# A change to a kernel

A Trainium2 kernel in raw Bass. Each change is traced through the code before it is run; then its result is given, and at the end why.

## The inputs

From the reference program:

~~~python
D_MODEL = 1024
BATCH = 1
SEQ = 512
DEPTH = 1
DEC_BATCH = 8
DEC_SEQ = 16
PAST_LEN = 256
CHUNK = 64
EPS = 1e-6
ROPE_BASE = 10000.0
RET_HEADS = 8
RET_DK = 64
RET_DV = 64
MLA_HEADS = 8
MLA_NOPE = 64
MLA_ROPE = 32
MLA_V = 64
MLA_Q_RANK = 256
MLA_KV_RANK = 256
Q_BLOCK = 128
RET_QK_W = RET_HEADS * RET_DK
RET_V_W = RET_HEADS * RET_DV
MLA_OUT_W = MLA_HEADS * MLA_V
MIX_W = RET_V_W + MLA_OUT_W
IN_COLS = 2 * RET_QK_W + 2 * RET_V_W + MLA_Q_RANK + MLA_KV_RANK + MLA_ROPE
PEER_HEADS = 8
PEER_N_KEYS = 128
PEER_N_EXPERTS = PEER_N_KEYS * PEER_N_KEYS
PEER_DK = 256
PEER_TOPK = 16
PEER_BLOCK = 256
kernel_name = 'hybrid_retention_mla_peer_stream'
_drawn_inputs = setup_inputs
def setup_inputs(seed: int = 0) -> dict:
    key = jax.random.key(seed)
    ks = jax.random.split(key, 20)
    f32 = jnp.float32
    def nrm(k, shape, scale):
        return jax.random.normal(k, shape, f32) * scale
    def gain(k, shape):
        return 1.0 + 0.02 * jax.random.normal(k, shape, f32)
    return {
        'x_prompt': nrm(ks[0], (BATCH, SEQ, D_MODEL), 1.0),
        'x_sample': nrm(ks[1], (DEC_BATCH, DEC_SEQ, D_MODEL), 1.0),
        'cache_mla_ckv': nrm(ks[2], (DEPTH, DEC_BATCH, PAST_LEN, MLA_KV_RANK), 1.0),
        'cache_mla_krope': nrm(ks[3], (DEPTH, DEC_BATCH, PAST_LEN, MLA_ROPE), 1.0),
        'state_retention': nrm(ks[4], (DEPTH, DEC_BATCH, RET_HEADS, RET_DK, RET_DV), 0.5),
        'ln1_w': gain(ks[5], (DEPTH, D_MODEL)),
        'w_in': nrm(ks[6], (DEPTH, D_MODEL, IN_COLS), D_MODEL ** -0.5),
        'ret_gn_w': gain(ks[7], (DEPTH, RET_V_W)),
        'mla_q_norm_w': gain(ks[8], (DEPTH, MLA_Q_RANK)),
        'mla_w_uq': nrm(ks[9], (DEPTH, MLA_Q_RANK, MLA_HEADS, MLA_NOPE + MLA_ROPE), MLA_Q_RANK ** -0.5),
        'mla_kv_norm_w': gain(ks[10], (DEPTH, MLA_KV_RANK)),
        'mla_w_uk': nrm(ks[11], (DEPTH, MLA_KV_RANK, MLA_HEADS, MLA_NOPE), MLA_KV_RANK ** -0.5),
        'mla_w_uv': nrm(ks[12], (DEPTH, MLA_KV_RANK, MLA_HEADS, MLA_V), MLA_KV_RANK ** -0.5),
        'w_o': nrm(ks[13], (DEPTH, MIX_W, D_MODEL), MIX_W ** -0.5),
        'ln2_w': gain(ks[14], (DEPTH, D_MODEL)),
        'peer_w_q': nrm(ks[15], (DEPTH, D_MODEL, PEER_HEADS * PEER_DK), D_MODEL ** -0.5),
        'peer_sub_keys': nrm(ks[16], (DEPTH, PEER_HEADS, 2, PEER_N_KEYS, PEER_DK // 2), (PEER_DK // 2) ** -0.5),
        'peer_u': nrm(ks[17], (DEPTH, PEER_N_EXPERTS, D_MODEL), D_MODEL ** -0.5),
        'peer_v': nrm(ks[18], (DEPTH, PEER_N_EXPERTS, D_MODEL), PEER_HEADS ** -0.5),
        'lnf_w': gain(ks[19], (D_MODEL,)),
    }
def setup_inputs(seed=0):
    import zlib
    import numpy as np
    out = dict(_drawn_inputs(seed))
    spreads = {}
    factors = {'ret_gn_w': 13.089,
     'mla_q_norm_w': 7.588,
     'mla_kv_norm_w': 2.736,
     'lnf_w': 22.76,
     'ln2_w': 13.378}
    for name, (base, spread) in spreads.items():
        noise = np.random.default_rng([zlib.crc32(name.encode()), seed]).standard_normal(out[name].shape)
        drawn = base * np.exp(spread * noise) if base else spread * noise
        out[name] = jnp.asarray(drawn.astype(out[name].dtype))
    for name, factor in factors.items():
        out[name] = (out[name] * factor).astype(out[name].dtype)
    return out
~~~

## The kernel

This version passes the check below. Parts that the changes do not touch are left out, as marked.

~~~python
from contextlib import ExitStack
import numpy as np
import concourse.bass as bass
from concourse import mybir
F32 = mybir.dt.float32
U32 = mybir.dt.uint32
ALU = mybir.AluOpType
ACT = mybir.ActivationFunctionType
AX_X = mybir.AxisListType.X
P = 128
D_MODEL = 1024
SEQ = 512
# ... lines 13 to 17 left out
HEADS = 8
HD = 64
ROPE = 32
RANK = 256
QD = HD + ROPE
IN_COLS = 4 * HEADS * HD + 2 * RANK + ROPE
PROMPT_TILES = SEQ // P
TILES = PROMPT_TILES + 1
SAMPLE = PROMPT_TILES
KD = D_MODEL // P
# ... lines 28 to 30 left out
HP = 2 * HEADS
PICKS = HEADS * TOPK
PARTS = 2
# ... lines 34 to 39 stand in the diff
SCALE = float(QD) ** -0.5
OFF_Q, OFF_K, OFF_V, OFF_G = 0, 512, 1024, 1536
# ... lines 42 to 49 stand in the diff
    return ([("rotate", 0, 2.2), ("turn_qk", 0, 1.8), ("ret_scores", 0, 1.1), ("ret_sums", 0, 1.4)] + states
            + [("ret_norm", 0, 1.4), ("silu", 0, 1.2), ("stats", 0, 0.5), ("latents", 0, 0.6)] + second_part
            + [("turn_c", 0, 0.6), ("q_rope", 0, 0.5), ("q_nope", 0, 1.5), ("q_lat", 0, 1.5), ("q_lat", 1, 0.8)]
            + [("attend", i, attend) for i in range(HEADS + 3)]
# ... lines 54 to 82 stand in the diff
def weigh_bank(g):
    return 0 if g % 2 == 0 and g < PARTS * SAMPLE else 1
def fill_at(number):
    g, at = divmod(number - LAG // DOTS, PART_UNITS)
    return g - 1 if at == 0 and 1 <= g <= NGROUPS else None
def finish_at(number):
    t, at = divmod(number - V_AFTER + 1, UNITS)
# ... lines 90 to 123 left out
def build(nc, a, out):
    g_sample = [float(np.exp(v * DEC_SEQ)) for v in log_decay()]
    ctx = ExitStack()
    with ctx:
        def sb(name, shape, dt=F32):
# ... lines 129 to 135 stand in the diff
        wblk = sb("wblk", [P, WB, D_MODEL])
        PJ, MIX, R = 0, 3072, 4096
        work = sb("work", [P, R + 8896])
# ... lines 139 to 155 left out
        ln1 = sb("ln1", [P, KD])
# ... lines 157 to 169 left out
        hbuf = sb("hbuf", [P, 2, D_MODEL])
        xn2 = sb("xn2", [P, D_MODEL])
        ybuf = sb("ybuf", [P, D_MODEL])
# ... lines 173 to 178 left out
        rstd1 = sb("rstd1", [P, TILES])
        stat = sb("stat", [P, 64])
        def wv(lo, n, parts=P, dt=None):
            return work[0:parts, lo:lo + n]
# ... lines 183 to 194 stand in the diff
        mix = wv(MIX, D_MODEL)
        qk = wv(R, 1024)
        rtmp = wv(R + 1024, 1024)
        q_t = three(wv(R + 2048, 1024, HD), HEADS)
# ... lines 199 to 242 left out
        F = [ctx.enter_context(nc.psum_tensor(f"F{i}", [P, 512], F32)) for i in range(4)]
        acc = ctx.enter_context(nc.psum_tensor("acc", [P, D_MODEL], F32))
        xps = ctx.enter_context(nc.psum_tensor("xps", [P, D_MODEL], F32))
        def f4(i, parts=P):
# ... lines 247 to 255 stand in the diff
        st_stored = [sem(f"st_stored{i}") for i in range(2)]
        keys_in = [sem(f"keys_in{i}") for i in range(2)]
        values_in = [sem(f"values_in{i}") for i in range(2)]
        outs_done = sem("outs_done")
        new_ckv_out = sem("new_ckv_out")
# ... lines 261 to 266 stand in the diff
        mm_ss, ev_ss, mm_su, ev_su, vm_ok = sem("mm_ss"), sem("ev_ss"), sem("mm_su"), sem("ev_su"), sem("vm_ok")
        kd_ok, state_ok = sem("kd_ok"), sem("state_ok")
# ... lines 269 to 278 left out
        wblk_used, sum_ok = sem("wblk_used"), sem("sum_ok")
        ms_2, root_2, x2_ok, tr_x2, ev_x2 = sem("ms_2"), sem("root_2"), sem("x2_ok"), sem("tr_x2"), sem("ev_x2")
        ev_pq, mm_ps, ev_ps = sem("ev_pq"), sem("mm_ps"), sem("ev_ps")
        bd_ok, be_ok, picks_ok = sem("bd_ok"), sem("be_ok"), sem("picks_ok")
        eidx_f_ok, tr_idx, idx_ok = sem("eidx_f_ok"), sem("tr_idx"), sem("idx_ok")
        u_in = [sem(f"u_in{i}") for i in range(U_SLOTS)]
        v_in = [sem(f"v_in{i}") for i in range(V_SLOTS)]
        xps_ok, dot_ok, rows_done = sem("xps_ok"), sem("dot_ok"), sem("rows_done")
# ... lines 287 to 304 stand in the diff
            return [(P * j, min(P, nkeys(t) - P * j)) for j in range((nkeys(t) + P - 1) // P)]
# ... lines 306 to 324 stand in the diff
            for dst, name in ((cos32, "cos32"), (sin32, "sin32"), (q_sample, "q_sample")):
                sp.dma_start(dst[:, :, :], a[name]).then_inc(consts_in[1], 16)
            sp.dma_start(w_uq[:, :, :], a["w_uq"].rearrange("(k p) n -> p k n", p=P)).then_inc(small_in, 16)
            sp.dma_start(w_ukt[:, :, :], a["w_ukt"]).then_inc(small_in, 16)
            sp.dma_start(w_uv[:, :, :], a["w_uv"].rearrange("(k p) n -> p k n", p=P)).then_inc(small_in, 16)
            for dst, name in ((ln2, "ln2"), (lnf, "lnf")):
                sp.dma_start(dst[:, :], a[name]).then_inc(gains_in, 16)
            sp.dma_start(subk[:, :, :], a["subk"]).then_inc(gains_in, 16)
            def store_y(t):
                sp.wait_ge(y_done, t + 1)
                dst = out["y_prompt"][P * t:P * t + P, :] if t < SAMPLE else out["y_sample"]
                sp.dma_start(dst, ybuf[:, :]).then_inc(y_out, 16)
            for t in range(TILES):
                if t == SAMPLE:
                    sp.wait_ge(state_ok, SAMPLE)
                    sp.dma_start(out["state_p"], state[:, :, :]).then_inc(outs_done, 16)
                    sp.wait_ge(ev_pv, SAMPLE * HEADS)
# ... lines 342 to 354 left out
                if t < SAMPLE:
                    sp.dma_start(out["ckv_p"][P * t:P * t + P, :], ckv[:, t, :]).then_inc(outs_done, 16)
# ... lines 357 to 359 left out
                dst = out["kr_p"][P * t:P * t + P, :] if t < SAMPLE else out["kr_s"]
# ... lines 361 to 371 stand in the diff
                if t == SAMPLE:
                    sp.wait_ge(new_ckv_out, 16)
                    for b in range(DEC_BATCH + 2):
                        if b < DEC_BATCH:
                            if b >= 2:
                                sp.wait_ge(mm_sc, SAMPLE * HEADS + b - 1)
# ... lines 378 to 380 left out
                        if b >= 2:
                            c = b - 2
                            if c >= 2:
                                sp.wait_ge(mm_pv, SAMPLE * HEADS + c - 1)
                            s = values_in[c % 2]
                            sp.dma_start(ca[c % 2], a["cache"][c].rearrange("(k p) c -> p k c", p=P)
                                         ).then_inc(s, 16)
# ... lines 388 to 402 stand in the diff
            store_y(SAMPLE)
            sp.wait_ge(y_out, 16 * TILES)
            sp.wait_ge(outs_done, 16 * (1 + SAMPLE + TILES))
            for i in range(2):
# ... lines 407 to 423 stand in the diff
                    pool.wait_ge(picks_ok, n // PART_PICKS + 1)
# ... lines 425 to 438 left out
            for n in range(TILES * PICKS + PART_PICKS + LAG):
                if n < TILES * PICKS:
                    gather_u(n)
                if n >= PART_PICKS + LAG:
                    gather_v(n - PART_PICKS - LAG)
# ... lines 444 to 472 stand in the diff
                        last = tr(dst[:, i, :], qk[:, HD * (4 * g + i):HD * (4 * g + i + 1)], ident[:, :])
# ... lines 474 to 512 left out
            def turn_c(t):
                kv_new = ckv[:, t, :] if t < SAMPLE else ckvn_s
                if t == 0:
                    pe.wait_ge(small_in, 16 * 3)
# ... lines 517 to 554 left out
            def scores(t, u):
# ... lines 556 to 561 left out
                dst = F[u % 2]
# ... lines 563 to 616 left out
            def w_o(t, i):
# ... lines 618 to 624 stand in the diff
                                  start=(k == 0), stop=(k == KD - 1), skip_group_check=True)
                    last.then_inc(wblk_used, 1)
# ... lines 627 to 633 left out
            def query(t, i):
# ... lines 635 to 638 left out
                if t >= 1 and i == 2:
                    pe.wait_ge(ev_w, PARTS * (t - 1) + 1)
# ... lines 641 to 647 stand in the diff
                                  start=(k == 0), stop=(k == KD - 1))
                    last.then_inc(wblk_used, 1)
            def key_scores(t, g):
# ... lines 651 to 653 left out
                if g >= 2:
                    pe.wait_ge(ev_ps, 4 * t + g - 1)
                for i in range(4):
                    hp = 4 * g + i
                    last = mm(f4(1 + g % 2)[:, i, :], pq_t[:, hp, :], subk[:, hp, :], start=True, stop=True)
# ... lines 659 to 664 stand in the diff
            def weigh(g):
                pe.wait_ge(wgt_ok, g + 1)
                if g >= PARTS * SAMPLE - 1:
                    pe.wait_ge(idx_ok, 2 * TILES)
# ... lines 669 to 673 left out
                tr(F[weigh_bank(g)][:, 0:P], wgt2, ident[:, :]).then_inc(tr_w, 1)
            def first_sum(t):
                if t >= 1:
                    pe.wait_ge(y_done, t)
                else:
                    pe.wait_ge(ev_in, NIN)
# ... lines 680 to 683 left out
            def add_row(q):
# ... lines 685 to 690 left out
                at = 512 * (i % 4) + ROPE * (i // 4)
                for c in range(2):
                    last = mm(acc[ROPE * (i % 4):ROPE * (i % 4) + ROPE, 512 * c:512 * c + 512],
                              spread_w[:, at:at + ROPE], vrow[q % V_SLOTS][:, 512 * c:512 * c + 512],
                              start=False, stop=False, skip_group_check=True)
                last.then_inc(rows_done, 1)
            def unit(number):
# ... lines 698 to 706 stand in the diff
                for number, (step, i, _) in enumerate(steps_of(t)):
# ... lines 708 to 738 left out
                    elif step == "query":
                        if i < HEADS:
# ... lines 741 to 746 stand in the diff
                        turn_idx(t)
# ... lines 748 to 753 left out
        def _(act):
            copy = nc.scalar.copy
            def token_roots(first, last):
                act.wait_ge(xs_in[first], 16 * (last - first))
                for t in range(first, last):
                    if t >= 1:
                        act.wait_ge(sq_done, t)
                    nc.scalar.activation(sq_junk, xs[t], ACT.Square, accum_out=ssq1[:, t:t + 1]
                                         ).then_inc(sq_done, 1)
                act.wait_ge(ms1, 1 + (first > 0))
# ... lines 764 to 785 stand in the diff
                    copy(dst, f4(g, HD)).then_inc(ev_qk, 1)
                nc.scalar.activation(sgm, pj[:, OFF_G:OFF_G + 512], ACT.Exp, scale=-1.0).then_inc(eg_ok, 1)
            def spread_copy(t, dst, g, src):
# ... lines 789 to 792 left out
            def turn_c(t):
# ... lines 794 to 797 left out
                copy(rt, F[3][0:ROPE, 0:P]).then_inc(ev_c, 1)
# ... lines 799 to 802 left out
            def q_lat(t, k):
                if k == 0:
                    for g, bank in ((0, 3), (1, 0)):
                        act.wait_ge(tr_pe, 2 * t + g + 1)
                        spread_copy(t, qpe_t, g, f4(bank, ROPE)).then_inc(ev_pe, 1)
# ... lines 808 to 830 left out
            def copy_values(t, u):
                act.wait_ge(mm_pv, t * HEADS + u + 1)
                src = F[3][:, 0:256].rearrange("p (k n) -> p k n", k=2)
                if t < SAMPLE:
                    copy(olat[:, :, u, :], src).then_inc(ev_pv, 1)
# ... lines 836 to 840 left out
            def values_up(t):
                act.wait_ge(mm_mo, t + 1)
                copy(mix[:, 512:1024], F[0][:, :]).then_inc(ev_mo, 1)
# ... lines 844 to 847 left out
            def turn_x2(t):
                for g in range(2):
# ... lines 850 to 856 stand in the diff
                copy(sc[:, 4 * g:4 * g + 4, :], f4(1 + g % 2)).then_inc(ev_ps, 1)
            def exp_gates(t, part):
                act.wait_ge(bd_ok, PARTS * t + part + 1)
# ... lines 860 to 868 left out
            def fill(g):
                act.wait_ge(ev_w, g + 1)
                if g == 0:
                    act.wait_ge(spread_zero, 1)
                else:
                    act.wait_ge(rows_done, PAIRS * g)
                for half in range(2):
                    part = slice(HD * half, HD * half + HD)
                    dst = spread_w[part, :].rearrange("p (j x) -> p j x", j=4)[:, :, half:512:34]
                    last = copy(dst, pair_w[part, :].rearrange("p (j m) -> p j m", j=4))
                last.then_inc(spread_ok, 1)
            def finish(t):
# ... lines 881 to 883 left out
                nc.scalar.activation(ybuf[:, :], acc[:, :], ACT.Square, accum_out=stat[:, 36:37]).then_inc(sq_f, 1)
                act.wait_ge(ms_f, t + 1)
                nc.scalar.activation(stat[:, 38:39], stat[:, 37:38], ACT.Sqrt).then_inc(root_f, 1)
            def unit(number):
                if fill_at(number) is not None:
                    fill(fill_at(number))
# ... lines 890 to 899 stand in the diff
                for number, (step, i, _) in enumerate(steps_of(t)):
# ... lines 901 to 927 left out
                        nc.scalar.activation(stat[:, 31:32], stat[:, 30:31], ACT.Sqrt).then_inc(root_2, 1)
# ... lines 929 to 940 stand in the diff
                        weigh(i)
# ... lines 942 to 947 left out
        def _(dve):
# ... lines 949 to 958 left out
            def rotate(dst, src, tmp, cos, sin, heads, half):
# ... lines 960 to 963 left out
                v.tensor_tensor(d[:, :, 0, :], s[:, :, 0, :], c, ALU.mult)
                v.tensor_tensor(m[:, :, 0, :], s[:, :, 1, :], sn, ALU.mult)
                v.tensor_tensor(d[:, :, 1, :], s[:, :, 1, :], c, ALU.mult)
# ... lines 967 to 994 stand in the diff
                kd = k_sample if t == SAMPLE else k_prompt
                v.tensor_tensor(three(kdec, HEADS), three(qk[:, 512:1024], HEADS), row(kd[:, :], HD), ALU.mult
                                ).then_inc(kd_ok, 1)
            def ret_scores(t):
                if t == SAMPLE:
                    dve.wait_ge(dmask_in, 16)
                for g in range(2):
                    dve.wait_ge(mm_s, 2 * t + g + 1)
                    v.tensor_tensor(s_td[g], f4(g), dmask[:, 4 * g:4 * g + 4, :], ALU.mult).then_inc(ev_s, 1)
            def sample_state(h):
# ... lines 1005 to 1010 left out
                v.tensor_tensor(ost[0], f8(h % 2), row(q_sample[:, h, :], HD), ALU.mult).then_inc(ev_ss, 1)
# ... lines 1012 to 1016 left out
                v.scalar_tensor_tensor(st_out[h % 2].rearrange("p b e -> p (b e)"),
                                       st_in[h % 2].rearrange("p b e -> p (b e)"), g_sample[h],
                                       F[3][0:HD, :], ALU.mult, ALU.add).then_inc(ev_su, 1)
            def ret_norm(t):
# ... lines 1021 to 1042 left out
                v.tensor_scalar(var, var, 1.0 / HD, EPS, ALU.mult, ALU.add).then_inc(ms_gn, 1)
            def silu(t):
                if t == 0:
                    dve.wait_ge(consts_in[1], 16 * 11)
# ... lines 1047 to 1054 left out
                v.tensor_tensor(mix[:, 0:512], ret_o, sgm, ALU.mult).then_inc(y_ok, 1)
# ... lines 1056 to 1064 left out
            def latents(t):
# ... lines 1066 to 1070 left out
                v.scalar_tensor_tensor(kv, pj[:, OFF_CKV:OFF_CKV + RANK], stat[:, 19:20], kvw[:, :],
                                       ALU.mult, ALU.mult).then_inc(c_ok, 1)
                rotate(kpe, pj[:, OFF_KPE:OFF_KPE + ROPE], ktmp, cos32[:, t, :], sin32[:, t, :], 1, ROPE // 2
                       ).then_inc(kpe_ok, 1)
            def maxima(t, u):
# ... lines 1076 to 1083 left out
                v.tensor_scalar(stat[:, 24 + u % 2:25 + u % 2], stat[:, 20 + u % 2:21 + u % 2], -SCALE, None,
                                ALU.mult).then_inc(nm_ok, 1)
            def normalise(t, u):
# ... lines 1087 to 1090 left out
                v.tensor_scalar(prob[u % 2][:, 0:nk], prob[u % 2][:, 0:nk], stat[:, 28 + u % 2:29 + u % 2], None,
# ... lines 1092 to 1098 stand in the diff
                link(v.tensor_tensor_reduce(xn2[:, :], h, h, 1.0, 0.0, ALU.mult, ALU.add, stat[:, 30:31]))
                v.tensor_scalar(stat[:, 30:31], stat[:, 30:31], 1.0 / D_MODEL, EPS, ALU.mult, ALU.add
                                ).then_inc(ms_2, 1)
            def norm2(t):
# ... lines 1103 to 1106 left out
                v.scalar_tensor_tensor(xn2[:, :], hbuf[:, t % 2, :], stat[:, 31:32], ln2[:, :],
                                       ALU.mult, ALU.mult).then_inc(x2_ok, 1)
# ... lines 1109 to 1128 left out
            def pairs(part):
# ... lines 1130 to 1133 left out
            def places(t, part):
# ... lines 1135 to 1147 left out
            def gates(t, part):
# ... lines 1149 to 1159 left out
            def best(i):
                top16(range(2 * i, 2 * i + 2), lambda i: candf[:, i % PART, :], bv, bj)
            def turn_idx(t):
                dve.wait_ge(tr_idx, t + 1)
                for half in range(2):
                    part = slice(HD * half, HD * half + HD)
                    src = F[1][part, 0:2 * P].rearrange("p (h j x) -> p h j x", h=PARTS, j=4)[:, :, :, half:ROPE:2]
                    dst = pair_idx[part, t % 2, :].rearrange("p (h m j) -> p h j m", h=PARTS, j=4)
                    v.tensor_copy(dst, src).then_inc(idx_ok, 1)
# ... lines 1169 to 1176 left out
            def first_dot(t):
                if t >= 1:
                    dve.wait_ge(dot_ok, PICKS * t)
                else:
                    dve.wait_ge(ev_in, NIN)
                v.tensor_copy(xps[:, :], xn2[:, :]).then_inc(xps_ok, 1)
# ... lines 1183 to 1188 left out
            def finish(t):
# ... lines 1190 to 1194 left out
                v.scalar_tensor_tensor(ybuf[:, :], acc[:, :], stat[:, 39:40], lnf[:, :],
                                       ALU.mult, ALU.mult).then_inc(y_done, 1)
# ... lines 1197 to 1207 left out
            for t in range(TILES):
# ... lines 1209 to 1216 stand in the diff
                        sample_state(i)
                    elif step == "ret_norm":
# ... lines 1219 to 1234 left out
                    elif step == "residual":
                        residual(t)
# ... lines 1237 to 1242 stand in the diff
                            pairs(0)
                            best(0)
# ... lines 1245 to 1273 left out
def kernel(**inputs):
# ... lines 1275 to 1277 left out
    con = np.ascontiguousarray
# ... lines 1279 to 1281 left out
    x_all = np.concatenate([x["x_prompt"][0], x["x_sample"].reshape(P, D_MODEL)], axis=0)
    cache = x["cache_mla_ckv"][0]
    arrays.update(
# ... lines 1285 to 1291 stand in the diff
        w_ukt=con(x["mla_w_uk"][0].transpose(2, 1, 0)),
        w_uv=con(x["mla_w_uv"][0].reshape(RANK, HEADS * HD)),
        w_o=con(x["w_o"][0]),
# ... lines 1295 to 1320 left out
~~~

## The check

Each version is built for the chip and then run in the instruction-level simulator with its race detector on. The run must end, and the outputs must be finite and agree with the reference within bounds. A version can fail by a data race, a semaphore race, a deadlock, NaN or inf, wrong values, a read of memory that it has not written, or a refusal by the build. The simulator fills memory that was never written with NaN and refuses most reads of bytes that still belong to an earlier tile.

## Change 1, to the kernel above

~~~diff
--- before.py
+++ after.py
@@ -34,6 +34,8 @@
 PART_PICKS = PICKS // PARTS
 PAIRS = P // 2
 NGROUPS = TILES * PARTS
+PAIRED = (0, 2)
+IN_BLOCKS = 21
 U_SLOTS = 7
 V_SLOTS = 8
 LAG = 16
@@ -42,8 +44,21 @@
 OFF_CQ, OFF_CKV, OFF_KPE = 2048, 2304, 2560
 MASKED = -1e30
 LOWEST = -3.0e38
+def boundary(t):
+    checks = [("keys", 2, 1.7), ("keys", 3, 1.7), ("pairs", 1, 0.5), ("best", 2, 1.4), ("best", 3, 1.4),
+              ("places", 1, 0.4), ("picks", 1, 2.6), ("gates", 1, 0.8)]
+    if t not in PAIRED:
+        return checks
+    cuts = (0, 0, 1, 2, 3, 4, 6, 8, IN_BLOCKS)
+    out = []
+    for i, check in enumerate(checks):
+        out.append(check)
+        out += [("project", b, 0.4) for b in range(cuts[i], cuts[i + 1])]
+    return out
+def block_base(t):
+    return t * (KD + HP) + IN_BLOCKS * sum(s < t for s in PAIRED)
 def steps_of(t):
-    attend = (1.2, 1.7, 2.1, 2.5, 2.0)[t]
+    attend = (1.2, 1.7, 2.6, 2.5, 2.0)[t]
     states = [("state", i, 0.8) for i in range(HEADS)] if t == SAMPLE else []
     second_part = [("weigh", PARTS * (t - 2) + 1, 0.3)] if t >= 2 else []
     first_part = [("weigh", PARTS * (t - 1), 0.3)] if t >= 1 else []
@@ -54,29 +69,27 @@
             + [("values_up", 0, 0.9), ("turn_mix", 0, 0.9)]
             + [("w_o", i, 1.5) for i in range(4)]
             + [("residual", 0, 1.5), ("norm2", 0, 1.0)] + first_part + [("turn_x2", 0, 0.9)]
-            + [("query", i, 1.5) for i in range(HEADS + 1)]
-            + [("keys", 2, 1.7), ("keys", 3, 1.7), ("pairs", 1, 0.5), ("best", 2, 1.4), ("best", 3, 1.4), ("places", 1, 0.4),
-               ("picks", 1, 2.6), ("gates", 1, 0.8), ("turn_idx", 0, 0.3)])
+            + [("query", i, 1.5) for i in range(HEADS + 1)] + boundary(t) + [("turn_idx", 0, 0.3)])
 DOTS = 2
 UNITS = PICKS // DOTS
 PART_UNITS = PART_PICKS // DOTS
 V_AFTER = PART_UNITS + LAG // DOTS
 ALL_UNITS = UNITS * TILES + V_AFTER
-RESERVE = 7
-EARLY = (("pairs", 1), ("best", 3), ("places", 1), ("gates", 1))
+ENDS = (13, 55, 121, 185, 249)
+EARLY = ((("pairs", 1), ("best", 3), ("places", 1), ("gates", 1))
+         + tuple(("project", b) for b in range(IN_BLOCKS - 9, IN_BLOCKS)))
 def slot_units(t):
     if t == 0:
         return [int((step, i) in EARLY) for step, i, _ in steps_of(t)]
     shares = [share for _, _, share in steps_of(t)]
-    total = UNITS - RESERVE - len(EARLY) if t == 1 else UNITS
+    total = ENDS[t] - ENDS[t - 1]
     upto = [round(total * sum(shares[:i]) / sum(shares)) for i in range(len(shares) + 1)]
     return [after - before for before, after in zip(upto, upto[1:])]
 def unit_span(t, step):
-    before = (0, len(EARLY))[t] if t < 2 else UNITS * (t - 1) - RESERVE
-    before += sum(slot_units(t)[:step])
+    before = (0, *ENDS)[t] + sum(slot_units(t)[:step])
     return range(before, before + slot_units(t)[step])
 def units_left():
-    return range(UNITS * SAMPLE - RESERVE, ALL_UNITS)
+    return range(ENDS[SAMPLE], ALL_UNITS)
 def weigh_at(number):
     g, at = divmod(number - 1, PART_UNITS)
     return g - 1 if at == 0 and PARTS * SAMPLE <= g <= NGROUPS else None
@@ -129,7 +142,7 @@
             return ctx.enter_context(nc.sbuf_tensor(name, shape, dt))
         def sem(name):
             return ctx.enter_context(nc.semaphore(name))
-        proj_d = nc.dram_tensor("proj_d", (TILES, P, IN_COLS), F32, kind="Internal").ap()
+        proj_d = nc.dram_tensor("proj_d", (len(PAIRED), P, IN_COLS), F32, kind="Internal").ap()
         rows = sb("rows", [P, U_SLOTS + V_SLOTS, D_MODEL])
         spread_w = sb("spread_w", [P, PAIRS * ROPE])
         WB = 3
@@ -183,12 +196,13 @@
         def three(ap, k):
             return ap.rearrange("p (k n) -> p k n", k=k)
         flat_rows = rows[:, :, :].rearrange("p s n -> p (s n)")
-        xt = three(flat_rows[:, 0:TILES * D_MODEL], KD)
-        win = [three(flat_rows[:, 5120 + 4096 * i:9216 + 4096 * i], KD) for i in range(2)]
-        win.append(three(spread_w[:, 0:KD * ROPE], KD))
-        stage = three(flat_rows[:, 13312:13312 + 4 * 512], 4)
-        xs = [wv(R, D_MODEL), hbuf[:, 0, :], hbuf[:, 1, :], xn2[:, :], ybuf[:, :]]
-        sq_junk = spread_w[:, D_MODEL:2 * D_MODEL]
+        win = [three(flat_rows[:, 4096 * i:4096 * i + 4096], KD) for i in range(3)]
+        xt = three(flat_rows[:, 12288:13312], KD)
+        win.append(three(flat_rows[:, 13312:13312 + KD * ROPE], KD))
+        sq_junk = flat_rows[:, 13568:13568 + D_MODEL]
+        xs = [wv(R, D_MODEL)] + [flat_rows[:, D_MODEL * i:D_MODEL * i + D_MODEL] for i in range(SAMPLE)]
+        xt_pair = three(wv(R, 2 * D_MODEL), KD)
+        stage = three(wv(R + 2 * D_MODEL, 2 * 512), 2)
         urow = [rows[:, i, :] for i in range(U_SLOTS)]
         vrow = [rows[:, U_SLOTS + i, :] for i in range(V_SLOTS)]
         pj = wv(PJ, IN_COLS)
@@ -247,9 +261,9 @@
             return F[i][0:parts, :].rearrange("p (k n) -> p k n", k=4)
         def f8(i, parts=P):
             return F[i][0:parts, :].rearrange("p (k n) -> p k n", k=8)
-        xt_in, xs_in, consts_in, small_in = (sem("xt0_in"), sem("xt_in")), (sem("xs0_in"), sem("xs_in")), (sem("consts0_in"), sem("consts_in")), sem("small_in")
-        win_in = [sem(f"win_in{i}") for i in range(3)]
-        stored = [sem(f"stored{i}") for i in range(4)]
+        xt_in, xs_in, consts_in, small_in = (sem("xt0_in"), sem("xt_pair_in")), (sem("xs0_in"), sem("xs_in")), (sem("consts0_in"), sem("consts_in")), sem("small_in")
+        win_in = [sem(f"win_in{i}") for i in range(4)]
+        stored = [sem(f"stored{i}") for i in range(2)]
         pj_in, xres_in, wblk_in = sem("pj_in"), sem("xres_in"), [sem(f"wblk_in{i}") for i in range(WB)]
         dmask_in, gains_in = sem("dmask_in"), sem("gains_in")
         st_landed = [sem(f"st_landed{i}") for i in range(2)]
@@ -261,6 +275,7 @@
         y_out = sem("y_out")
         sq_done, ms1, root1, rstd1_ok = sem("sq_done"), sem("ms1"), sem("root1"), sem("rstd1_ok")
         xt_ok, mm_in, ev_in = sem("xt_ok"), sem("mm_in"), sem("ev_in")
+        xt_pair_ok, ev_pj = sem("xt_pair_ok"), sem("ev_pj")
         dve_step, act_step = sem("dve_step"), sem("act_step")
         qk_ok, tr_qk, ev_qk = sem("qk_ok"), sem("tr_qk"), sem("ev_qk")
         mm_s, ev_s, mm_oi, mm_os, mm_up = sem("mm_s"), sem("ev_s"), sem("mm_oi"), sem("mm_os"), sem("mm_up")
@@ -287,18 +302,10 @@
         gel_ok, wgt_ok, tr_w, ev_w, spread_zero, spread_ok = (sem("gel_ok"), sem("wgt_ok"), sem("tr_w"), sem("ev_w"),
                                                               sem("spread_zero"), sem("spread_ok"))
         sq_f, ms_f, root_f, y_done = sem("sq_f"), sem("ms_f"), sem("root_f"), sem("y_done")
-        second = [3, 4, 0, 1, 2, 5]
-        items = [(cb, 0) for cb in range(6)] + [(cb, t) for cb in second for t in range(1, TILES)]
-        loads = [(0, 0), (1, 1), (2, 0), (3, 1), (4, 0), (5, 2), (0, 1), (1, 0), (2, 1)]
-        NIN = len(items)
-        last_beside = [name for name, i, _ in steps_of(0)].index("query") + HEADS - 1
-        halves = 2 * (NIN - 6)
-        def beside_first(step):
-            at = [halves * min(k, last_beside + 1) // (last_beside + 1) for k in (step, step + 1)]
-            return [(6 + m // 2, m % 2) for m in range(at[0], at[1])]
+        loads = [(0, 0), (1, 1), (2, 2), (3, 0), (4, 1), (5, 3)]
+        NIN = len(loads)
         banks = [acc[:, 0:512], acc[:, 512:1024], xps[:, 0:512], xps[:, 512:1024]]
         width = [512] * 5 + [ROPE]
-        stores = [16 * len(range(6 + (i - 6) % 4, NIN, 4)) for i in range(4)]
         def nkeys(t):
             return P * (t + 1) if t < SAMPLE else PAST + DEC_SEQ
         def pieces(t):
@@ -306,19 +313,18 @@
         block = ctx.enter_context(nc.Block())
         @block.sync
         def _(sp):
-            sp.dma_start(xt[:, :, 0:P], a["x_t"][:, :, 0:P]).then_inc(xt_in[0], 16)
+            sp.dma_start(xt, a["x_t"][:, :, 0:P]).then_inc(xt_in[0], 16)
             sp.dma_start(ln1[:, :], a["ln1"]).then_inc(xt_in[0], 16)
             sp.dma_start(xs[0], a["x_all"][0:P, :]).then_inc(xs_in[0], 16)
-            sp.wait_ge(win_in[0], 16 * 2)
+            sp.wait_ge(win_in[1], 16)
             for dst, name in ((cos64, "cos64"), (sin64, "sin64"), (dmask, "d_prompt")):
                 sp.dma_start(dst[:, :, :], a[name]).then_inc(consts_in[0], 16)
             for dst, name in ((k_prompt, "k_prompt"), (ident, "ident")):
                 sp.dma_start(dst[:, :], a[name]).then_inc(consts_in[0], 16)
-            sp.wait_ge(win_in[0], 16 * 3)
-            sp.dma_start(xt[:, :, P:], a["x_t"][:, :, P:]).then_inc(xt_in[1], 16)
+            sp.wait_ge(mm_in, 4)
             for t in range(1, TILES):
                 sp.dma_start(xs[t], a["x_all"][P * t:P * t + P, :]).then_inc(xs_in[1], 16)
-            sp.wait_ge(mm_in, 6)
+            sp.wait_ge(mm_in, NIN)
             for dst, name in ((gnw, "gn"), (q_prompt, "q_prompt"), (qnw, "qn"), (kvw, "kvn"), (s_decay, "s_decay"),
                               (k_sample, "k_sample"), (own, "own"), (count16, "count16")):
                 sp.dma_start(dst[:, :], a[name]).then_inc(consts_in[1], 16)
@@ -361,11 +367,11 @@
                 sp.dma_start(dst, kpe).then_inc(outs_done, 16)
                 if t >= 2:
                     sp.wait_ge(sum_ok, t - 1)
-                else:
-                    sp.wait_ge(sq_done, TILES)
                 sp.dma_start(hbuf[:, t % 2, :], a["x_all"][P * t:P * t + P, :]).then_inc(xres_in, 16)
-                if 1 <= t < SAMPLE:
-                    sp.dma_start(pj, proj_d[t + 1]).then_inc(pj_in, 16)
+                if t - 1 in PAIRED:
+                    for i in range(2):
+                        sp.wait_ge(stored[i], 48 * (t // 2 + 1))
+                    sp.dma_start(pj, proj_d[t // 2]).then_inc(pj_in, 16)
                 if t == SAMPLE - 1:
                     sp.wait_ge(ev_s, 2 * SAMPLE)
                     sp.dma_start(dmask[:, :, :], a["d_sample"]).then_inc(dmask_in, 16)
@@ -388,15 +394,23 @@
                             sp.dma_start(ca_n[c % 2], out["ckv_s"][DEC_SEQ * c:DEC_SEQ * c + DEC_SEQ, :]
                                          ).then_inc(s, 16)
                 for i in range(KD + HP):
-                    n = t * (KD + HP) + i
+                    n = block_base(t) + i
                     if n >= WB:
                         sp.wait_ge(wblk_used, n - WB + 1)
                     src = a["w_o"][P * i:P * i + P, :] if i < KD else a["w_q"][i - KD]
                     sp.dma_start(wblk[:, n % WB, :], src).then_inc(wblk_in[n % WB], 16)
-                if t == 0:
-                    for i in range(4):
-                        sp.wait_ge(stored[i], stores[i])
-                    sp.dma_start(pj, proj_d[1]).then_inc(pj_in, 16)
+                if t in PAIRED:
+                    for b in range(IN_BLOCKS):
+                        n = block_base(t) + KD + HP + b
+                        sp.wait_ge(wblk_used, n - WB + 1)
+                        if b < IN_BLOCKS - 1:
+                            dst, src = wblk[:, n % WB, :], a["w_in"][b // 4, :, D_MODEL * (b % 4):D_MODEL * (b % 4 + 1)]
+                        else:
+                            dst, src = wblk[:, n % WB, 0:KD * ROPE], a["w_in_pe"]
+                        sp.dma_start(dst, src).then_inc(wblk_in[n % WB], 16)
+                        if b == 1:
+                            sp.wait_ge(mm_ps, 4 * (t + 1))
+                            sp.dma_start(xt_pair, a["x_t"][:, :, P * (t + 1):P * (t + 3)]).then_inc(xt_in[1], 16)
                 if t >= 2:
                     store_y(t - 2)
             store_y(SAMPLE - 1)
@@ -407,17 +421,14 @@
                 sp.wait_ge(st_stored[i], 16 * HEADS // 2)
         @block.gpsimd
         def _(pool):
-            for n, (cb, buf) in enumerate(loads):
-                if n >= 2 and buf < 2:
-                    pool.wait_ge(mm_in, n - 1 if n < 6 else 6 + SAMPLE * (n - 5))
-                pool.dma_start(win[buf][:, :, 0:width[cb]],
-                               a["w_in"][:, 512 * cb:512 * cb + width[cb]].rearrange("(k p) n -> p k n", p=P)
-                               ).then_inc(win_in[buf], 16)
+            for cb, buf in loads:
+                if cb in (3, 4):
+                    pool.wait_ge(mm_in, cb - 2)
+                src = a["w_in"][cb] if cb < 5 else a["w_in_pe"]
+                pool.dma_start(win[buf].rearrange("p k n -> p (k n)"), src).then_inc(win_in[buf], 16)
+            nc.gpsimd.memset(spread_w[:, :], 0.0).then_inc(spread_zero, 1)
             pool.wait_ge(mm_in, NIN)
             pool.wait_ge(sq_done, TILES)
-            nc.gpsimd.memset(spread_w[:, :], 0.0).then_inc(spread_zero, 1)
-            for i in range(4):
-                pool.wait_ge(stored[i], stores[i])
             def gather_u(n):
                 t, pick = divmod(n, PICKS)
                 if n % PART_PICKS == 0:
@@ -444,29 +455,42 @@
         @block.tensor
         def _(pe):
             mm, tr = nc.tensor.matmul, nc.tensor.transpose
-            def project_in(n, half):
-                cb, t = items[n]
-                load = cb if n < 6 or cb >= 3 else 6 + cb
-                buf = loads[load][1]
-                if t <= 1 and half == 0:
-                    pe.wait_ge(win_in[buf], 16 * sum(b == buf for _, b in loads[:load + 1]))
-                if half == 0:
-                    pe.wait_ge(xt_ok, KD if t == 0 else 2 * KD)
-                if n >= 4 and half == 0:
-                    pe.wait_ge(ev_in, n - 3)
-                for k in range(KD // 2 * half, KD // 2 * half + KD // 2):
-                    last = mm(banks[n % 4][:, 0:width[cb]], xt[:, k, P * t:P * t + P],
-                              win[buf][:, k, 0:width[cb]], start=(k == 0), stop=(k == KD - 1))
-                if half == 1:
-                    last.then_inc(mm_in, 1)
-            for n in range(6):
-                for half in range(2):
-                    project_in(n, half)
+            def project_first(cb, buf):
+                pe.wait_ge(win_in[buf], 16 * (1 + (cb in (3, 4))))
+                pe.wait_ge(xt_ok, KD)
+                if cb >= 4:
+                    pe.wait_ge(ev_in, cb - 3)
+                for k in range(KD):
+                    last = mm(banks[cb % 4][:, 0:width[cb]], xt[:, k, :], win[buf][:, k, :],
+                              start=(k == 0), stop=(k == KD - 1))
+                last.then_inc(mm_in, 1)
+            for cb, buf in loads:
+                project_first(cb, buf)
             pe.wait_ge(consts_in[0], 16 * 5)
+            def project(t, b):
+                p, cb = t // 2, b // 4
+                n = block_base(t) + KD + HP + b
+                if b == 0:
+                    pe.wait_ge(xt_pair_ok, KD * (p + 1))
+                if b % 4 == 0:
+                    if cb < 2:
+                        pe.wait_ge(ev_ps, 4 * t + 3 + cb)
+                    else:
+                        pe.wait_ge(ev_pj, 12 * p + 2 * (cb - 1))
+                pe.wait_ge(wblk_in[n % WB], 16 * (n // WB + 1))
+                ks = range(2 * (b % 4), 2 * (b % 4) + 2) if cb < 5 else range(KD)
+                for i, k in enumerate(ks):
+                    for tile in range(2):
+                        last = mm(F[2 * (cb % 2) + tile][:, 0:width[cb]], xt_pair[:, k, P * tile:P * tile + P],
+                                  wblk[:, n % WB, width[cb] * i:width[cb] * i + width[cb]],
+                                  start=(k == 0), stop=(k == KD - 1), skip_group_check=True)
+                last.then_inc(wblk_used, 1)
             def turn_qk(t):
                 pe.wait_ge(qk_ok, t + 1)
                 if t >= 1:
                     pe.wait_ge(idx_ok, 2 * t)
+                if t - 1 in PAIRED:
+                    pe.wait_ge(ev_pj, 12 * (t // 2 + 1))
                 for g in range(4):
                     dst = f4(g, HD)
                     for i in range(4):
@@ -618,7 +642,7 @@
                 if i == 0:
                     pe.wait_ge(ev_mix, 2 * (t + 1))
                 for k in (2 * i, 2 * i + 1):
-                    n = t * (KD + HP) + k
+                    n = block_base(t) + k
                     pe.wait_ge(wblk_in[n % WB], 16 * (n // WB + 1))
                     for half, bank in ((0, 3), (1, 0)):
                         last = mm(F[bank][:, :], mix_t[:, k, :], wblk[:, n % WB, 512 * half:512 * half + 512],
@@ -641,7 +665,7 @@
                 if g >= 2 and i % 2 == 0:
                     pe.wait_ge(ev_pq, 4 * t + g - 1)
                 for hp in (2 * i, 2 * i + 1):
-                    n = t * (KD + HP) + KD + hp
+                    n = block_base(t) + KD + hp
                     pe.wait_ge(wblk_in[n % WB], 16 * (n // WB + 1))
                     for k in range(KD):
                         last = mm(f4(bank)[:, hp % 4, :], wblk[:, n % WB, P * k:P * k + P], x2_t[:, k, :],
@@ -659,6 +683,8 @@
                 last.then_inc(mm_ps, 1)
             def turn_idx(t):
                 pe.wait_ge(eidx_f_ok, PARTS * (t + 1))
+                if t in PAIRED:
+                    pe.wait_ge(ev_pj, 12 * (t // 2) + 10)
                 for part in range(PARTS):
                     last = tr(F[1][:, P * part:P * part + P], eidx_f[:, P * part:P * part + P], ident[:, :])
                 last.then_inc(tr_idx, 1)
@@ -698,9 +724,6 @@
                 for n in rows_at(number):
                     add_row(n)
             def run_units(t, step):
-                if t == 0:
-                    for n, half in beside_first(step):
-                        project_in(n, half)
                 for number in unit_span(t, step):
                     unit(number)
             for t in range(TILES):
@@ -741,6 +764,8 @@
                             query(t, i)
                         if i >= 2 and i % 2 == 0:
                             key_scores(t, i // 2 - 1)
+                    elif step == "project":
+                        project(t, i)
                     elif step == "weigh":
                         weigh(i)
                     elif step == "turn_idx":
@@ -764,22 +789,33 @@
                 nc.scalar.activation(rstd1[:, first:last], ssq1[:, first:last], ACT.Sqrt).then_inc(root1, 1)
             token_roots(0, 1)
             act.wait_ge(rstd1_ok, 1)
-            def project_in(n):
-                cb, t = items[n]
-                act.wait_ge(mm_in, n + 1)
-                if n >= 10:
-                    act.wait_ge(stored[n % 4], 16 * ((n - 6) // 4))
-                dst = pj[:, 512 * cb:512 * cb + width[cb]] if t == 0 else stage[:, n % 4, 0:width[cb]]
-                nc.scalar.activation(dst, banks[n % 4][:, 0:width[cb]], ACT.Copy, scale=rstd1[:, t:t + 1]
-                                     ).then_inc(ev_in, 1)
-                if t >= 1:
-                    act.wait_ge(ev_in, n + 1)
-                    act.dma_start(proj_d[t, :, 512 * cb:512 * cb + width[cb]], dst).then_inc(stored[n % 4], 16)
-            for n in range(6):
-                project_in(n)
-            token_roots(1, TILES)
-            act.wait_ge(rstd1_ok, 2)
+            for cb in range(NIN):
+                act.wait_ge(mm_in, cb + 1)
+                nc.scalar.activation(pj[:, 512 * cb:512 * cb + width[cb]], banks[cb % 4][:, 0:width[cb]], ACT.Copy,
+                                     scale=rstd1[:, 0:1]).then_inc(ev_in, 1)
+            def scale_pair(t):
+                act.wait_ge(xt_in[1], 16 * (t // 2 + 1))
+                for k in range(KD):
+                    nc.scalar.activation(xt_pair[:, k, :], xt_pair[:, k, :], ACT.Copy, scale=ln1[:, k:k + 1]
+                                         ).then_inc(xt_pair_ok, 1)
+            def project(t, cb):
+                p, w = t // 2, width[cb]
+                act.wait_ge(wblk_used, block_base(t) + KD + HP + min(4 * cb + 4, IN_BLOCKS))
+                if t == 0 and cb == 0:
+                    act.wait_ge(rstd1_ok, 2)
+                nc.scalar.activation(pj[:, 512 * cb:512 * cb + w], F[2 * (cb % 2)][:, 0:w], ACT.Copy,
+                                     scale=rstd1[:, t + 1:t + 2]).then_inc(ev_pj, 1)
+                if 3 * p + cb // 2 > 0:
+                    act.wait_ge(stored[cb % 2], 16 * (3 * p + cb // 2))
+                nc.scalar.activation(stage[:, cb % 2, 0:w], F[2 * (cb % 2) + 1][:, 0:w], ACT.Copy,
+                                     scale=rstd1[:, t + 2:t + 3]).then_inc(ev_pj, 1)
+                act.wait_ge(ev_pj, 12 * p + 2 * cb + 2)
+                act.dma_start(proj_d[p, :, 512 * cb:512 * cb + w], stage[:, cb % 2, 0:w]
+                              ).then_inc(stored[cb % 2], 16)
             def turn_qk(t):
+                if t - 1 in PAIRED:
+                    for i in range(2):
+                        act.wait_ge(stored[i], 48 * (t // 2 + 1))
                 for g in range(4):
                     act.wait_ge(tr_qk, 4 * t + g + 1)
                     dst = (q_t, q_t, k_t, k_t)[g][:, 4 * (g % 2):4 * (g % 2) + 4, :]
@@ -850,7 +886,9 @@
                     act.wait_ge(tr_x2, 2 * t + g + 1)
                     copy(x2_t[:, 4 * g:4 * g + 4, :], f4(1 + g)).then_inc(ev_x2, 1)
             def copy_queries(t, g):
-                act.wait_ge(wblk_used, t * (KD + HP) + KD + 4 * g + 4)
+                if g == 0:
+                    act.wait_ge(outs_done, 32 * (t + 1))
+                act.wait_ge(wblk_used, block_base(t) + KD + 4 * g + 4)
                 copy(pq_t[:, 4 * g:4 * g + 4, :], f4(3 if g % 2 == 0 else 0)).then_inc(ev_pq, 1)
             def copy_key_scores(t, g):
                 act.wait_ge(mm_ps, 4 * t + g + 1)
@@ -890,10 +928,6 @@
                 if finish_at(number) is not None:
                     finish(finish_at(number))
             def run_units(t, step):
-                if t == 0:
-                    for n, half in beside_first(step):
-                        if half == 1:
-                            project_in(n)
                 for number in unit_span(t, step):
                     unit(number)
             for t in range(TILES):
@@ -929,12 +963,19 @@
                     elif step == "turn_x2":
                         turn_x2(t)
                     elif step == "query":
+                        if t == 0 and i == 0:
+                            token_roots(1, TILES)
                         if i % 2 == 1 and i < HEADS:
                             copy_queries(t, i // 2)
                         if i >= 2 and i % 2 == 0:
                             copy_key_scores(t, i // 2 - 1)
                         if i == 8:
+                            if t in PAIRED:
+                                scale_pair(t)
                             exp_gates(t, 0)
+                    elif step == "project":
+                        if i % 4 == 3 or i == IN_BLOCKS - 1:
+                            project(t, i // 4)
                     elif step == "picks":
                         exp_gates(t, i)
                     elif step == "weigh":
@@ -967,28 +1008,27 @@
                 link(v.tensor_tensor(m[:, :, 1, :], s[:, :, 0, :], sn, ALU.mult))
                 v.tensor_tensor(d[:, :, 0, :], d[:, :, 0, :], m[:, :, 0, :], ALU.subtract)
                 return v.tensor_tensor(d[:, :, 1, :], d[:, :, 1, :], m[:, :, 1, :], ALU.add)
-            def scale_xt(first, last):
-                dve.wait_ge(xt_in[first], 16 if first else 32)
-                for k in range(KD):
-                    v.tensor_scalar(xt[:, k, P * first:P * last], xt[:, k, P * first:P * last], ln1[:, k:k + 1], None,
-                                    ALU.mult).then_inc(xt_ok, 1)
+            dve.wait_ge(xt_in[0], 32)
+            for k in range(KD):
+                v.tensor_scalar(xt[:, k, :], xt[:, k, :], ln1[:, k:k + 1], None, ALU.mult).then_inc(xt_ok, 1)
             def token_roots(first, last):
                 dve.wait_ge(sq_done, last)
                 v.tensor_scalar(ssq1[:, first:last], ssq1[:, first:last], 1.0 / D_MODEL, EPS, ALU.mult, ALU.add
                                 ).then_inc(ms1, 1)
-                dve.wait_ge(root1, 1 + first)
+                dve.wait_ge(root1, 1 + (first > 0))
                 v.reciprocal(rstd1[:, first:last], rstd1[:, first:last]).then_inc(rstd1_ok, 1)
-            scale_xt(0, 1)
             token_roots(0, 1)
-            scale_xt(1, TILES)
             dve.wait_ge(consts_in[0], 16 * 5)
             o3 = three(ret_o, HEADS)
             def rotate_qk(t):
                 if t == 0:
-                    dve.wait_ge(ev_in, 6)
+                    dve.wait_ge(ev_in, NIN)
+                elif t - 1 in PAIRED:
+                    dve.wait_ge(picks_ok, PARTS * t)
+                    dve.wait_ge(ev_pj, 12 * (t // 2 + 1))
                 else:
                     dve.wait_ge(picks_ok, PARTS * t)
-                    dve.wait_ge(pj_in, 16 * t)
+                    dve.wait_ge(pj_in, 16 * (t // 2))
                 rotate(qk, pj[:, 0:1024], rtmp, cos64[:, t, :], sin64[:, t, :], 2 * HEADS, HD // 2
                        ).then_inc(qk_ok, 1)
                 dve.wait_ge(qk_ok, t + 1)
@@ -1092,7 +1132,7 @@
                                 ALU.mult).then_inc(p_ok, 1)
             def residual(t):
                 h = hbuf[:, t % 2, :]
-                dve.wait_ge(wblk_used, t * (KD + HP) + KD)
+                dve.wait_ge(wblk_used, block_base(t) + KD)
                 dve.wait_ge(xres_in, 16 * (t + 1))
                 v.tensor_tensor(h[:, 0:512], h[:, 0:512], F[3][:, :], ALU.add)
                 link(v.tensor_tensor(h[:, 512:1024], h[:, 512:1024], F[0][:, :], ALU.add))
@@ -1209,8 +1249,6 @@
                 for number, (step, i, _) in enumerate(steps_of(t)):
                     if step == "rotate":
                         rotate_qk(t)
-                        if t == 0:
-                            token_roots(1, TILES)
                     elif step == "ret_scores":
                         ret_scores(t)
                     elif step == "state":
@@ -1237,6 +1275,8 @@
                     elif step == "norm2":
                         norm2(t)
                     elif step == "query":
+                        if t == 0 and i == 0:
+                            token_roots(1, TILES)
                         if i == 3 or i == 5:
                             key_top16(t, (i - 3) // 2)
                         elif i == 6:
@@ -1285,7 +1325,8 @@
         x_all=x_all,
         x_t=con(x_all.T.reshape(KD, P, TILES * P).transpose(1, 0, 2)),
         ln1=con(x["ln1_w"][0].reshape(KD, P).T),
-        w_in=con(x["w_in"][0]),
+        w_in=con(x["w_in"][0][:, 0:2560].reshape(KD, P, 5, 512).transpose(2, 1, 0, 3).reshape(5, P, KD * 512)),
+        w_in_pe=con(x["w_in"][0][:, 2560:].reshape(KD, P, ROPE).transpose(1, 0, 2).reshape(P, KD * ROPE)),
         gn=spread(x["ret_gn_w"][0]), qn=spread(x["mla_q_norm_w"][0]), kvn=spread(x["mla_kv_norm_w"][0]),
         ln2=spread(x["ln2_w"][0]), lnf=spread(x["lnf_w"]),
         w_uq=con(x["mla_w_uq"][0].reshape(RANK, HEADS * QD)),
~~~

### Trace

1. Hunks in order.
- `PAIRED`, `IN_BLOCKS`, `boundary`, `block_base`: new step list and weight-block numbering.
- `attend` share of tile 2 becomes 2.6; `ENDS` replaces `RESERVE`; `EARLY` gains nine project steps.
- `proj_d` shrinks to two pairs.
- `win`, `xt`, `xs`, `sq_junk`, `xt_pair` and `stage` move.
- Semaphores: `win_in` four, `stored` two, new `xt_pair_ok`, `ev_pj`.
- Sync queue: input loads, pj reload, 21 extra blocks through `wblk`, pair load. GpSimd: six loads.
- TensorE: `project_first`, `project`, waits in `turn_qk` and `turn_idx`.
- ScalarE: `scale_pair`, `project`, waits in `turn_qk` and `copy_queries`; token roots moved.
- VectorE: first scaling, roots, `rotate_qk` waits. Host: `w_in` regrouped, `w_in_pe`.

2. First projection. In `flat_rows`, the three large `win` buffers take 0..12288, `xt` to 13312, `win[3]` to 13568, `sq_junk` to 14592, inside 15360. `loads` reuses `win[0]` for cb 3 after `mm_in` 1 and `win[1]` for cb 4 after `mm_in` 2; TensorE waits 32 there. Banks 0 and 1 are reused after `ev_in` 1 and 2. The host array is [5, 128, 8*512], which matches `three(.., KD)`.

3. Do `xs[1..4]` overwrite a window in use? They occupy 0..4096, which is `win[0]`, last read by cb 3. `sp.wait_ge(mm_in, 4)` closes it. The gathers that later claim these rows wait for `sq_done` TILES. The spread memset no longer shares bytes with a window or the junk area.

4. Weight blocks. `block_base` gives 0, 45, 69, 114, 138. At t=0 the projection blocks are n=24..44. For b=0 the load waits `wblk_used` 22, b=1 waits 23, b=2 waits 24, b=20 waits 42. Slot waits `16 * (n // WB + 1)` match one 16 per use. The pair load follows `mm_ps` 4, which needs only query blocks already sent, so no cycle arises there.

5. PSUM banks in `project`. cb 0 uses F0/F1 after `ev_ps` 3, and key group 2 lives in F1. cb 1 uses F2/F3 after `ev_ps` 4. cb 2 waits `ev_pj` 2, cb 3 waits 4, cb 4 waits 6, cb 5 waits 8. `turn_idx` writes F1 after `ev_pj` 10, the count after cb 4. Each bank's accumulation for cb opens with `start` at k=0 only. These agree.

6. pj hand-over. Six cb give 12 `ev_pj` and 48 on each `stored`. `rotate_qk` waits 12 at t=1 and 24 at t=3; at t=2 and t=4 it waits `pj_in` 16 and 32, from the loads issued at t=1 and t=3. `stage` is reused after `stored[cb % 2]` 16, 32, and so on. `qk`, `rtmp` and `q_t` overlay `xt_pair` and `stage`; the `ev_pj` and `stored` waits close those. Other overlays lie in left-out lines.

7. `outs_done` 32*(t+1): two stores per prompt tile give 32 per tile; at t=4 `state_p` and `kr_s` bring 160. At t=3, could `state_p` supply the 128? It is issued after the last query block load, which needs `wblk_used` past group 2, hence `ev_pq` from after this wait. No.

8. The unit schedule. Does each weigh step come after the dots of its part? A unit covers `DOTS` = 2 picks and a part is 32 units. Part g needs units up to 32(g+1)-1.
Tile 0 runs 0..12. Tile 1 has 42 units and shares totalling 69.6; before `("weigh", 0)` the sum is 44.1, so round(26.61)=27 and units 13..39 are done. Part 0 needs 31. `fill_at(40)` gives fill(0), and unit 40 falls in query 0, after the weigh step. That works.

9. Tile 2: `ENDS[2] - ENDS[1]` = 66, starting at unit 55. Shares: 6.5 + 3.7 + 0.3 + 4.9 + 28.6 + 1.8 + 6 + 2.5 + 0.3 + 0.9 + 13.5 + 10.5 + 8.4 + 0.3 = 88.2. `second_part` is `("weigh", 1)`, preceded by 10.2. round(66*10.2/88.2) = round(7.63) = 8, so units 55..62 are done. The weigh step itself ends at round(7.86) = 8 and holds no unit. Turn_c ends at round(8.31) = 8. Unit 63 first appears in `q_rope`, at round(8.68) = 9.
So weigh(1), which needs picks 64..127, is placed before unit 63, which has picks 126 and 127. In the old schedule tile 2 had 64 units from 57 and total 74.3: round(8.79)=9, units to 65, which was enough.

10. Who waits on whom? The bodies of ScalarE and VectorE weigh are left out. The names `dot_ok`, `gel_ok`, `wgt_ok` and TensorE's printed `pe.wait_ge(wgt_ok, g + 1)` show a chain of dots, gelu, gate multiply, transpose. The weighting of part 1 cannot be correct without its last two dots. If ScalarE waits for 128 dots and VectorE waits for the gelu before its product, VectorE stands at weigh(1) with unit 63 behind it in its own in-order queue. ScalarE then waits for dots that VectorE never reaches, and TensorE waits on `wgt_ok` 2. That is a cycle. The exact wait values are unseen.

11. Other parts. weigh(2) in tile 2: round(66*54.3/88.2)=41, units to 95, exactly enough. Tile 3, weigh(3): round(64*10.2/78.7)=8 from 121, units to 128, needing 127. Tile 4, weigh(5): 13 from 185, units to 197, needing 191. First dot of tile 1 (unit 64) comes well before residual(2) overwrites `xn2`. Only part 1 falls short, by one unit.

12. Weighing. Buffers, banks and the new semaphores show no fault on printed lines. The remaining fault is the placement of unit 63 behind weigh(1) in tile 2. It is independent of timing. With waits on the dot count, the run is expected to stop with the three compute engines waiting on each other; without them the result would be wrong values or a race, which is less likely. The forecast is a deadlock.

Verdict before the run: it deadlocks (chance of passing: 13 in 100).

### Result

The version deadlocked.

~~~text
DeadlockException: Deadlock detected!
simulate(): machine quiescent with 19 timeline(s) still parked — deadlock:
  core 0 I-10703: parked on SemWait { wait: SyncWait { sync_type: semaphore, id: 221, ant_name: Some("dot_ok"), wait_mode: sem_ge_imm, wait_value: Some(128), wait_reg: None }, receive_overhead_ns: 8 }
  core 0 I-12367: parked on SemWait { wait: SyncWait { sync_type: semaphore, id: 223, ant_name: Some("gel_ok"), wait_mode: sem_ge_imm, wait_value: Some(2), wait_reg: None }, receive_overhead_ns: 11 }
  core 0 I-1285: parked on SemWait { wait: SyncWait { sync_type: semaphore, id: 221, ant_name: Some("dot_ok"), wait_mode: sem_ge_imm, wait_value: Some(127), wait_reg: None }, receive_overhead_ns: 8 }
[cut]
~~~

## Trying a fix

Steps 9 and 10 found it. `dot_ok` 128 counts unit 63's dots, and `gel_ok` 2 belongs to `weigh(1)`, likely parked on VectorE ahead of them. `dot_ok` 127 is likely a gather behind it. The message is cut. Starting tile 2 one unit later supplies unit 63.

~~~diff
--- before.py
+++ after.py
@@ -76,5 +76,5 @@
 V_AFTER = PART_UNITS + LAG // DOTS
 ALL_UNITS = UNITS * TILES + V_AFTER
-ENDS = (13, 55, 121, 185, 249)
+ENDS = (13, 56, 121, 185, 249)
 EARLY = ((("pairs", 1), ("best", 3), ("places", 1), ("gates", 1))
          + tuple(("project", b) for b in range(IN_BLOCKS - 9, IN_BLOCKS)))
~~~

Tile 2 runs round(65*10.2/88.2) = 8 units, 56..63, before `weigh(1)`, and round(65*54.3/88.2) = 40, to 95, before `weigh(2)`. Tile 1 keeps round(43*44.1/69.6) = 27, so `fill(0)` at unit 40 stays behind `weigh(0)`; with 57 it would not. Tiles 3 and 4 are unchanged. The main risk is a fault that the deadlock hid, in overlays or waits on left-out lines. Chance of passing: 72 in 100.

The patched version passed the check.

The pass confirms that the missing unit was the fault, and the patch cures it; it was not run on a chip. One of tile 2's 66 units moves to tile 1, and the rest of the change stays. The margin is thin: 7.517 rounds up to 8. Tying the waits on `dot_ok` and `gel_ok` to engines guessed at left-out lines.

## Why change 1 failed

A consumer step may stand in a hand-made schedule only after the last unit that it needs, because work behind it in the same in-order queue cannot release it. Before the change tile 2 began at unit 57, and that start covered the need. The rule comes from the code and the message. A chip would hang too: the Trainium skill's page on debugging hangs lists unsatisfiable semaphore waits as a cause, and VectorE and ScalarE queues are strict FIFO.

The trace in hindsight. The forecast of a deadlock was right, for the real cause. Steps 8, 9 and 11 hold in their recounted shares: 26.61, 7.63, 7.86, 8.31, 8.68, the earlier schedule's 8.79, and 40.63, 8.29 and 13.35. Step 9 decided it.

Step 10 rested on left-out weigh bodies; the waits in the message settle that doubt in favour of a cycle. Its claim about TensorE and `wgt_ok` 2 is not visible in the part of the message that is shown. Step 6 left other overlays open; the patched version keeps the same buffers and waits, and its pass shows no simulator fault there.

To carry over. When a change retimes a hand-made static interleaving, recompute for every consumer step the last producer unit placed before it, rounding included, and compare it with the unit that completes the consumer's input; here the shortfall was one unit.
